# A change to a kernel

A Trainium2 kernel in Tile for eight cores. Each change is traced through the code before it is run; then its result is given, and at the end why.

## The inputs

From the reference program:

~~~python
D_MODEL = 2048
BATCH = 1
SEQ = 256
DEPTH = 1
A_HEADS = 16
A_HEAD_DIM = 128
A_PATTERNS = ((128, 1), (512, 4), (2048, 16))
A_BLOCK = 128
A_WIDTH = A_HEADS * A_HEAD_DIM
B_HEADS = 16
Q_LORA = 512
KV_LORA = 512
QK_NOPE = 128
QK_ROPE = 64
V_HEAD = 128
ROPE_THETA = 10000.0
Q_BLOCK = 128
N_KEYS = 128
N_EXPERTS = N_KEYS * N_KEYS
PEER_HEADS = 8
PEER_QDIM = 256
PEER_TOPK = 16
PEER_CHUNK = 128
LN_EPS = 1e-5
RMS_EPS = 1e-6
ALPHA = (2.0 * DEPTH) ** 0.25
BETA = (8.0 * DEPTH) ** -0.25
NEG = -1e30
IN_SIZES = (A_WIDTH, A_WIDTH, A_WIDTH, Q_LORA, KV_LORA, QK_ROPE, 2 * D_MODEL)
IN_WIDTH = sum(IN_SIZES)
IN_SPLITS = tuple(int(v) for v in np.cumsum(IN_SIZES)[:-1])
kernel_name = 'hybrid_dilated_mla_peer_deepnorm'
~~~

The reference program's inputs, by name, type and shape, before any split over the cores:

~~~text
x: bfloat16 [1, 256, 2048]
w_in: bfloat16 [1, 2048, 11328]
b_gates: bfloat16 [1, 4096]
a_w_out: bfloat16 [1, 2048, 2048]
mla_q_norm: bfloat16 [1, 512]
mla_w_uq: bfloat16 [1, 512, 3072]
mla_kv_norm: bfloat16 [1, 512]
mla_w_ukv: bfloat16 [1, 512, 4096]
mla_w_out: bfloat16 [1, 2048, 2048]
w_out: bfloat16 [1, 2048, 2048]
ln1_g: bfloat16 [1, 2048]
ln1_b: bfloat16 [1, 2048]
peer_w_query: bfloat16 [1, 2048, 2048]
peer_sub_keys_1: bfloat16 [1, 128, 128]
peer_sub_keys_2: bfloat16 [1, 128, 128]
peer_expert_down: bfloat16 [1, 16384, 2048]
peer_expert_up: bfloat16 [1, 16384, 2048]
ln2_g: bfloat16 [1, 2048]
ln2_b: bfloat16 [1, 2048]
~~~

## The kernel

This version passes the check below.

~~~python
import math
import ml_dtypes
import numpy as np
import concourse.bass as bass
import concourse.tile as tile
from concourse import mybir
F32 = mybir.dt.float32
BF = mybir.dt.bfloat16
F16 = mybir.dt.float16
U16 = mybir.dt.uint16
ALU = mybir.AluOpType
AF = mybir.ActivationFunctionType
AX = mybir.AxisListType
GROUPS = [list(range(8))]
ALPHA = 2.0 ** 0.25
KB = 1024
_CORES = ("core_a", "core_b", "hbm")
def input_shard_spec():
    return {
        "a_w_out": (None, None, _CORES),
        "mla_w_uq": (None, None, _CORES),
        "mla_w_ukv": (None, None, _CORES),
        "mla_w_out": (None, None, _CORES),
        "w_out": (None, _CORES, None),
        "peer_w_query": (None, None, _CORES),
        "peer_expert_down": (None, _CORES, None),
        "peer_expert_up": (None, _CORES, None),
    }
def _alibi_tables():
    out = np.zeros((8, 128, 2, 2, 384), dtype=ml_dtypes.bfloat16)
    i = np.arange(256)[:, None]
    j = np.arange(256)[None, :]
    d = i - j
    cnt = ((d >= 0) & (d <= 128)).astype(np.float64)
    cnt += (d >= 0) & (d % 4 == 0)
    cnt += (d >= 0) & (d % 16 == 0)
    for head in range(16):
        slope = 2.0 ** (-8.0 * (head + 1) / 16)
        val = np.where(cnt > 0, -slope * d + np.log(np.maximum(cnt, 0.5)), -1e30)
        hi = val.astype(ml_dtypes.bfloat16)
        lo = np.where(cnt > 0, val - hi.astype(np.float64), 0.0).astype(ml_dtypes.bfloat16)
        for part, m in enumerate((hi, lo)):
            out[head // 2, :, part, head % 2, 0:128] = m[0:128, 0:128]
            out[head // 2, :, part, head % 2, 128:384] = m[128:256, :]
    return out.reshape(8, 128, 1536)
def _rope_table():
    half = 32
    inv = (np.float32(10000.0) ** (-np.arange(half, dtype=np.float32) / half)).astype(np.float32)
    ang = np.arange(256, dtype=np.float32)[:, None] * inv[None, :]
    c = np.cos(ang).T.astype(np.float32)
    s = np.sin(ang).T.astype(np.float32)
    swap = np.zeros((64, 64), np.float32)
    for m in range(64):
        swap[(m + 32) % 64, m] = 1.0
    return np.concatenate(
        [np.concatenate([c, c], 0), np.concatenate([-s, s], 0), swap], 1
    )
def kernel(tc: tile.TileContext, ins: dict, outs: list) -> None:
    nc = tc.nc
    v, sc, te, gp, sy = nc.vector, nc.scalar, nc.tensor, nc.gpsimd, nc.sync
    pid = sy.partition_id()
    pidv = v.partition_id()
    with (
        tc.sbuf_pool(name="arena", bufs=1) as ar,
        tc.sbuf_pool(name="small", bufs=1) as sm,
        tc.sbuf_pool(name="work", bufs=2) as wk,
        tc.psum_pool(name="pmm", bufs=4) as pmm,
        tc.psum_pool(name="plg", bufs=2) as plg,
        tc.psum_pool(name="ptp", bufs=2) as ptp,
    ):
        def at(off, shape, dt, name):
            return ar.tile(shape, dt, name=name, offset=int(off))
        bump = {"p": 36 * KB}
        slots = {}
        def early(shape, dt, name):
            size = int(np.prod(shape[1:])) * mybir.dt.size(dt)
            size = -(-size // 32) * 32
            t = at(bump["p"], shape, dt, name)
            bump["p"] += size
            assert bump["p"] <= 64 * KB, name
            return t
        def early2(shape, dt, name):
            n, offs = slots.setdefault(name, [0, []])
            if n < 2:
                offs.append(bump["p"])
                t = early(shape, dt, f"{name}{n}")
            else:
                t = at(offs[n % 2], shape, dt, f"{name}{n}")
            slots[name][0] += 1
            return t
        def rsqrt(y, x, tmp):
            I32 = mybir.dt.int32
            v.tensor_scalar(tmp.bitcast(I32), x.bitcast(I32), 1, None, op0=ALU.logical_shift_right)
            v.tensor_scalar(y.bitcast(I32), tmp.bitcast(I32), -1.0, 1597463007.0, op0=ALU.mult, op1=ALU.add)
            for _ in range(3):
                v.scalar_tensor_tensor(tmp, y, -0.5, y, op0=ALU.mult, op1=ALU.mult)
                v.tensor_tensor(tmp, tmp, x, op=ALU.mult)
                v.scalar_tensor_tensor(y, tmp, 1.5, y, op0=ALU.add, op1=ALU.mult)
        def mm(name="mm"):
            return pmm.tile([128, 512], F32, name="mm")
        def lg():
            return plg.tile([128, 512], F32, name="lg")
        def xchg(out, in_, **word):
            with tc.collective(replica_groups=GROUPS, shared_outs=[out], sems=1) as cc:
                (s,) = cc.sems
                cc.remote_dma_broadcast_einops(out, in_, remote_sem=s, **word)
                cc.wait_inc(s, 16, acquire=[out])
        def load_rows(t, src):
            src = src.rearrange("(k p) c -> p k c", p=128)
            return [lambda k=k: sy.dma_start(out=t[:, k : k + 2], in_=src[:, k : k + 2]) for k in range(0, 16, 2)]
        stack = tc.manual_schedule(
            engines={mybir.EngineType.PE, mybir.EngineType.DVE, mybir.EngineType.Activation, mybir.EngineType.SP}
        )
        stack.__enter__()
        identf = sm.tile([128, 128], F32, name="identf")
        gp.memset(identf[:], 0.0)
        gp.affine_select(
            out=identf[:], in_=identf[:], compare_op=ALU.not_equal, fill=1.0, base=0,
            pattern=[[-1, 128]], channel_multiplier=1,
        )
        identb = sm.tile([128, 128], BF, name="identb")
        identh = sm.tile([128, 128], F16, name="identh")
        onesf = sm.tile([128, 128], F32, name="onesf")
        gp.memset(onesf[:], 1.0 / 2048)
        onesb = sm.tile([128, 2], BF, name="onesb")
        gp.memset(onesb[:], 1.0)
        cmask = sm.tile([128, 128], BF, name="cmask")
        gp.memset(cmask[:], 0.0)
        gp.affine_select(
            out=cmask[:], in_=cmask[:], compare_op=ALU.is_ge, fill=-1e30, base=0,
            pattern=[[-1, 128]], channel_multiplier=1,
        )
        iota16 = sm.tile([128, 16], F16, name="iota16")
        gp.iota(iota16[:], pattern=[[1, 16]], base=0, channel_multiplier=0, allow_small_or_imprecise_dtypes=True)
        xn = at(0, [128, 8, 512], BF, "xn")
        xs = ins["x"][0].rearrange("(c j) (a d) -> a j c d", j=32, a=4)
        for a in range(4):
            (sy if a % 2 == 0 else sc).dma_start(out=xn[32 * a : 32 * a + 32], in_=xs[a])
        w_in = ins["w_in"][0]
        def load_win(t, col, eng=sy):
            src = w_in[:, col].rearrange("(a b j q) c -> a q j b c", a=4, b=8, q=2)
            for a in range(4):
                for q in range(2):
                    eng.dma_start(out=t[32 * a : 32 * a + 32, :, q, :], in_=src[a, q])
        wc = at(96 * KB, [128, 8, 2, 128], BF, "wc")
        load_win(wc[:], bass.ds(pid * 128 + 6144, 128))
        wkr = at(100 * KB, [128, 8, 2, 64], BF, "wkr")
        wqk = [at((102 + 8 * m) * KB, [128, 8, 2, 256], BF, f"wqk{m}") for m in range(2)]
        wv = at(118 * KB, [128, 8, 2, 256], BF, "wv")
        wg = [at((126 + 8 * m) * KB, [128, 8, 2, 256], BF, f"wg{m}") for m in range(2)]
        vrow = sm.tile([4, 128], BF, name="vrow")
        nrow = sm.tile([8, 128], BF, name="nrow")
        gp.dma_start(out=nrow[0:4, :], in_=ins["mla_q_norm"][0].rearrange("(k p) -> k p", k=4))
        gp.dma_start(out=nrow[4:8, :], in_=ins["mla_kv_norm"][0].rearrange("(k p) -> k p", k=4))
        load_win(wkr[:], slice(7168, 7232), gp)
        load_win(wqk[0][:], bass.ds(pid * 256, 256))
        lrow = sm.tile([32, 256], BF, name="lrow")
        for n, nm in enumerate(("ln1_g", "ln1_b", "ln2_g", "ln2_b")):
            sy.dma_start(
                out=lrow[8 * n : 8 * n + 8, :].rearrange("b (a i) -> b a i", a=4),
                in_=ins[nm][0].rearrange("(a b i) -> b a i", a=4, b=8),
            )
        for hf in range(2):
            sy.dma_start(
                out=vrow[2 * hf : 2 + 2 * hf, :],
                in_=ins["b_gates"][0][bass.ds(pid * 256 + 2048 * hf, 256)].rearrange("(m p) -> m p", m=2),
            )
        load_win(wqk[1][:], bass.ds(pid * 256 + 2048, 256))
        load_win(wv[:], bass.ds(pid * 256 + 4096, 256))
        ed = ins["peer_expert_down"][0].rearrange("(e c j) (a d) -> e a j c d", c=4, j=32, a=4)
        EdT, nats = {}, {}
        def load_ed(et):
            nat = at((152, 156, 184, 188)[et % 4] * KB, [128, 4, 512], BF, f"nat{et}")
            for a in range(4):
                sy.dma_start(out=nat[32 * a : 32 * a + 32], in_=ed[et, a])
            nats[et] = nat
        abias = at(149 * KB, [128, 1536], BF, "abias")
        ab_d = nc.inline_tensor(_alibi_tables(), name="c_alibi")
        sy.dma_start(out=abias[:], in_=ab_d[:][bass.ds(pid, 1)].rearrange("o p f -> (o p) f"))
        uq = at(142 * KB, [128, 4, 384], BF, "uq")
        sy.dma_start(out=uq[:], in_=ins["mla_w_uq"][0].rearrange("(k p) c -> p k c", p=128))
        rope_d = nc.inline_tensor(_rope_table(), name="c_rope")
        rope = early([64, 576], F32, "rope")
        sy.dma_start(out=rope[:], in_=rope_d[:])
        ropec, ropes, swp = rope[:, 0:256], rope[:, 256:512], rope[:, 512:576]
        load_ed(0)
        ukv = at(145 * KB, [128, 4, 512], BF, "ukv")
        sy.dma_start(out=ukv[:], in_=ins["mla_w_ukv"][0].rearrange("(k p) c -> p k c", p=128))
        load_win(wg[0][:], bass.ds(pid * 256 + 7232, 256))
        load_ed(1)
        load_win(wg[1][:], bass.ds(pid * 256 + 7232 + 2048, 256))
        load_ed(2)
        load_ed(3)
        awo = at(64 * KB, [128, 16, 256], BF, "awo")
        mwo = at(72 * KB, [128, 16, 256], BF, "mwo")
        wout = at(80 * KB, [128, 2, 2048], BF, "wout")
        wq = at(88 * KB, [128, 8, 2, 256], BF, "wq")
        krows = sm.tile([128, 2, 128], BF, name="krows")
        wq_s = ins["peer_w_query"][0].rearrange("(a b j q) c -> a j b (q c)", a=4, b=8, q=2)
        after = {
            3: load_rows(awo, ins["a_w_out"][0]),
            7: load_rows(mwo, ins["mla_w_out"][0]),
            8: [
                lambda k=k, q=q: sy.dma_start(
                    out=wout[:, k, q : q + 512], in_=ins["w_out"][0][128 * k : 128 * k + 128, q : q + 512]
                )
                for q in range(0, 2048, 512)
                for k in range(2)
            ],
            13: [lambda m=m: sy.dma_start(out=krows[:, m, :], in_=ins[f"peer_sub_keys_{m + 1}"][0]) for m in range(2)]
            + [
                lambda a=a, b=b: sy.dma_start(
                    out=wq[32 * a : 32 * a + 32, b : b + 4].rearrange("p b q c -> p b (q c)"), in_=wq_s[a][:, b : b + 4]
                )
                for a in range(4)
                for b in range(0, 8, 4)
            ],
        }
        for f in after[3]:
            f()
        chunks = {"n": 0, "limit": 9}
        def blocks(out, lo, src):
            v.transpose(
                out[:].rearrange("p b t q -> p b (t q)").bitcast(F32)[:, :, lo : lo + 32],
                src.bitcast(F32).rearrange("p (b j) -> p b j", j=32),
            )
        def tr_to(n):
            tr(max(0, n - chunks["n"]))
        def tr(n):
            for _ in range(n):
                et, c = divmod(chunks["n"], 4)
                if et >= chunks["limit"]:
                    return
                if c == 0:
                    EdT[et] = at(4 * et * KB, [128, 8, 128, 2], BF, f"EdT{et}")
                blocks(EdT[et], 32 * c, nats[et][:, c, :])
                chunks["n"] += 1
                if c == 3 and et + 4 < 16:
                    load_ed(et + 4)
                    for f in after.get(et + 4, ()):
                        f()
        xT = at(160 * KB, [128, 8, 256, 2], BF, "xT")
        for c in range(8):
            blocks(xT, 32 * c, xn[:, c, :])
        v.tensor_copy(identb[:], identf[:])
        vecs = sm.tile([128, 76], F32, name="vecs")
        pst = ptp.tile([128, 1024], BF, name="tp")
        te.transpose(pst[:, 0:8], nrow[:], identb[0:8, 0:8])
        v.tensor_copy(vecs[:, 68:76], pst[:, 0:8])
        gown = sm.tile([128, 1], F32, name="gown")
        v.tensor_copy(gown[:], vecs[:, bass.ds(pidv + 68, 1)])
        bgh = sm.tile([128, 4], F32, name="bgh")
        TILES = [(b, q) for b in range(8) for q in range(2)]
        def proj(out, w, lo, width):
            for n, (b, q) in enumerate(TILES):
                te.matmul(out, w[:, b, q, lo : lo + width], xT[:, b, :, q], start=n == 0, stop=n == 15)
        csend = early([128, 130], F32, "csend")
        ps = mm()
        proj(ps[:, 0:256], wc, 0, 128)
        sc.activation(csend[:, 0:128].bitcast(F16), ps[:, 0:256], AF.Identity, scale=gown[:, 0:1])
        sqc = early([128, 256], BF, "sqc")
        sc.activation(sqc[:], ps[:, 0:256], AF.Square)
        qT = early([128, 2, 256], F16, "qT")
        kT = early([128, 2, 256], F16, "kT")
        vA = early([128, 2, 256], F16, "vA")
        crecv = early([128, 8, 130], F32, "crecv")
        for hh in range(2):
            ps = mm()
            proj(ps[:, 0:256], wqk[0], 128 * hh, 128)
            sc.activation(qT[:, hh, :], ps[:, 0:256], AF.Copy, scale=128.0 ** -0.5)
            if hh == 1:
                ps = lg()
                for t in range(2):
                    te.matmul(
                        ps[:, t : t + 1], sqc[:, 128 * t : 128 * t + 128], onesb[:, 0:1], start=True, stop=True
                    )
                v.tensor_copy(csend[:, 128:130], ps[:, 0:2])
                xchg(crecv[:], csend[:], repeat="R p f -> S p R f")
                v.tensor_copy(identh[:], identf[:])
                sel16f = sm.tile([128, 16], F32, name="sel16f")
                v.tensor_reduce(
                    sel16f[:], identf[:].rearrange("p (r t) -> p t r", t=16), axis=AX.X, op=ALU.add
                )
                sel16 = sm.tile([128, 16], F16, name="sel16")
                v.tensor_copy(sel16[:], sel16f[:])
                tpv = ptp.tile([128, 1024], BF, name="tp")
                te.transpose(tpv[:, 64:68], vrow[:], identb[0:4, 0:4])
                for q in range(2):
                    te.transpose(tpv[:, 32 * q : 32 * q + 32], lrow[:, q::2], identb[0:32, 0:32])
                v.tensor_scalar(bgh[:], tpv[:, 64:68], 0.5, None, op0=ALU.mult)
                v.tensor_copy(
                    vecs[:, 0:64].rearrange("p (n b q) -> p q n b", n=4, q=2),
                    tpv[:, 0:64].rearrange("p (q n b) -> p q n b", q=2, n=4),
                )
                xown = sm.tile([128, 16, 32], F32, name="xown")
                for it in range(2):
                    for q in range(2):
                        v.tensor_scalar(
                            xown[:].rearrange("p (b q) (i t) -> p q i b t", q=2, i=2)[:, q, it],
                            xT[:, :, bass.ds(pidv * 16 + 128 * it, 16), q], ALPHA, None, op0=ALU.mult,
                        )
        for hh in range(2):
            ps = mm()
            proj(ps[:, 0:256], wqk[1], 128 * hh, 128)
            sc.copy(kT[:, hh, :], ps[:, 0:256])
        for t in range(2):
            ps = mm()
            for n, (b, q) in enumerate(TILES):
                te.matmul(
                    ps[:, 0:256], xT[:, b, 128 * t : 128 * t + 128, q], wv[:, b, q, :], start=n == 0, stop=n == 15
                )
            sc.copy(vA[:, t, :], ps[:, 0:256])
        crec = [crecv[:, r, 0:128].bitcast(F16) for r in range(8)]
        ab = abias[:].rearrange("p (s h c) -> p s h c", s=2, h=2)
        asend = sm.tile([128, 2, 256], F16, name="asend")
        bsend = sm.tile([128, 2, 256], F16, name="bsend")
        qn = early([128, 2, 256], F16, "qn")
        kn = early([128, 2, 256], F16, "kn")
        qr = early([64, 2, 256], F16, "qr")
        krr = early([64, 256], F16, "krr")
        vB = early([128, 2, 256], F16, "vB")
        rms = early([128, 2, 2], F32, "rms")
        rsc = early([128, 2], F32, "rsc")
        units = [(br, hh, it) for br in "AB" for hh in range(2) for it in range(2)]
        state = {}
        def step1(u):
            br, hh, it = units[u]
            L = 128 * (it + 1)
            tk = slice(128 * it, 128 * it + 128)
            ps = lg()
            m = wk.tile([128, 4], F32, name="sm_m")
            if br == "A":
                lo = 0 if it == 0 else 128
                te.matmul(ps[:, 0:L], qT[:, hh, tk], kT[:, hh, 0:L], start=True, stop=False)
                te.matmul(ps[:, 0:L], identb[:], ab[:, 0, hh, lo : lo + L], start=False, stop=False)
                te.matmul(ps[:, 0:L], identb[:], ab[:, 1, hh, lo : lo + L], start=False, stop=True)
                scale = 1.0
            else:
                te.matmul(ps[:, 0:L], qn[:, hh, tk], kn[:, hh, 0:L], start=True, stop=False)
                te.matmul(ps[:, 0:L], qr[:, hh, tk], krr[:, 0:L], start=False, stop=False)
                te.matmul(ps[:, L - 128 : L], identb[:], cmask[:], start=False, stop=True)
                scale = rsc[:, it : it + 1]
            v.reduce_max(m[:, 0:1], ps[:, 0:L], axis=AX.X)
            v.tensor_scalar(m[:, 1:2], m[:, 0:1], scale, -1.0, op0=ALU.mult, op1=ALU.mult)
            e = early2([128, 256], F32, "sm_e")
            sc.activation(e[:, 0:L], ps[:, 0:L], AF.Exp, bias=m[:, 1:2], scale=scale, accum_out=m[:, 2:3])
            state[u] = [m, e]
        def step2(u):
            br, hh, it = units[u]
            L = 128 * (it + 1)
            m, e = state[u]
            v.reciprocal(m[:, 3:4], m[:, 2:3])
            p = early2([128, 256], F16, "sm_p")
            v.tensor_scalar(p[:, 0:L], e[:, 0:L], m[:, 3:4], None, op0=ALU.mult)
            state[u] = p
        def step3(u):
            br, hh, it = units[u]
            L = 128 * (it + 1)
            p = state[u]
            tp = ptp.tile([128, 1024], F16, name="tp")
            for jt in range(it + 1):
                te.transpose(tp[:, 128 * jt : 128 * jt + 128], p[:, 128 * jt : 128 * jt + 128], identh[:])
            pt = early2([128, 256], F16, "sm_pt")
            sc.copy(pt[:, 0:L], tp[:, 0:L])
            state[u] = pt
        def step4(u):
            br, hh, it = units[u]
            pt = state[u]
            vt, out = (vA, asend) if br == "A" else (vB, bsend)
            ps = mm()
            for jt in range(it + 1):
                te.matmul(
                    ps[:, 0:128], vt[:, jt, 128 * hh : 128 * hh + 128], pt[:, 128 * jt : 128 * jt + 128],
                    start=jt == 0, stop=jt == it,
                )
            v.tensor_copy(out[:, hh, 128 * it : 128 * it + 128], ps[:, 0:128])
        krf = early([64, 256], F32, "krf")
        qrf = early([64, 512], F32, "qrf")
        rt1 = early([64, 512], F32, "rt1")
        rkb = early([128, 256], F32, "rkb")
        def rope_apply(out, src, w, tmp):
            n = w // 256
            ps = mm()
            te.matmul(ps[0:64, 0:w], swp, src, start=True, stop=True)
            def rest():
                v.tensor_tensor(
                    tmp.rearrange("p (n t) -> p n t", n=n), ps[0:64, 0:w].rearrange("p (n t) -> p n t", n=n),
                    ropes.unsqueeze(1).to_broadcast([64, n, 256]), op=ALU.mult,
                )
                v.tensor_tensor(
                    src.rearrange("p (n t) -> p n t", n=n), src.rearrange("p (n t) -> p n t", n=n),
                    ropec.unsqueeze(1).to_broadcast([64, n, 256]), op=ALU.mult,
                )
                v.tensor_tensor(out, src, tmp, op=ALU.add)
            later.append(rest)
        def f_kr():
            ps = mm()
            proj(ps[0:64, 0:256], wkr, 0, 64)
            sc.copy(krf[:], ps[0:64, 0:256])
        diag = early([128, 256], F32, "diag")
        def f_rms():
            ss = early([128, 2, 2], F32, "ss")
            v.tensor_reduce(
                ss[:], crecv[:, :, 128:130].rearrange("p (g r) t -> p g t r", g=2), axis=AX.X, op=ALU.add,
            )
            rmt = early([128, 2, 2], F32, "rmt")
            v.tensor_scalar(ss[:], ss[:], 1.0 / 512, 1e-6, op0=ALU.mult, op1=ALU.add)
            flat = lambda t: t[:].rearrange("p a b -> p (a b)")
            rsqrt(flat(rms), flat(ss), flat(rmt))
            v.tensor_scalar(rsc[:], rms[:, 0, :], 192.0 ** -0.5, None, op0=ALU.mult)
            for t in range(2):
                v.tensor_scalar(
                    diag[:, 128 * t : 128 * t + 128], identf[:], rms[:, 1, t : t + 1], 2048.0,
                    op0=ALU.mult, op1=ALU.mult,
                )
        def f_qr():
            ps = mm()
            for hh in range(2):
                for k in range(4):
                    te.matmul(
                        ps[0:64, 256 * hh : 256 * hh + 256], uq[:, k, 192 * hh + 128 : 192 * hh + 192],
                        crec[k], start=k == 0, stop=k == 3,
                    )
            sc.copy(qrf[:], ps[0:64, :])
        def f_rkb():
            ps = mm()
            te.matmul(ps[:, 0:256], onesf[:], diag[:], start=True, stop=True)
            sc.copy(rkb[:], ps[:, 0:256])
        def f_qn(hh):
            ps = mm()
            for k in range(4):
                te.matmul(ps[:, 0:256], uq[:, k, 192 * hh : 192 * hh + 128], crec[k], start=k == 0, stop=k == 3)
            sc.copy(qn[:, hh, :], ps[:, 0:256])
        def f_kn(hh):
            ps = mm()
            for k in range(4):
                te.matmul(ps[:, 0:256], ukv[:, k, 256 * hh : 256 * hh + 128], crec[4 + k], start=k == 0, stop=k == 3)
            later.append(lambda: v.tensor_tensor(kn[:, hh, :], ps[:, 0:256], rkb[:], op=ALU.mult))
        ukv_v = ukv[:].rearrange("p k (h c) -> p k h c", h=2)
        def f_v(t):
            ps = mm()
            for k in range(4):
                te.matmul(
                    ps[:, 0:256].rearrange("p (h c) -> p h c", h=2), crec[4 + k][:, 128 * t : 128 * t + 128],
                    ukv_v[:, k, :, 128:256], start=k == 0, stop=k == 3,
                )
            sc.activation(vB[:, t, :], ps[:, 0:256], AF.Copy, scale=rms[:, 1, t : t + 1])
        gates = sm.tile([128, 4, 256], F16, name="gates")
        later = []
        def f_gate(n):
            hf, m = divmod(n, 2)
            ps = mm()
            proj(ps[:, 0:256], wg[hf], 128 * m, 128)
            th = early2([128, 256], F32, "th")
            sc.activation(th[:], ps[:, 0:256], AF.Tanh, bias=bgh[:, n : n + 1], scale=0.5)
            later.append(lambda: v.tensor_scalar(gates[:, n, :], th[:], 0.5, 0.5, op0=ALU.mult, op1=ALU.add))
        def f_rope():
            rope_apply(qr[:].rearrange("p h t -> p (h t)"), qrf[:], 512, rt1[:])
            rope_apply(krr[:], krf[:], 256, rt1[:, 0:256])
        wo_out = []
        def f_ya(m):
            if m == 0:
                wo_out.append(mm())
            ps = wo_out[0]
            for k in range(16):
                te.matmul(
                    ps[:, 256 * m : 256 * m + 256], awo[:, k, 128 * m : 128 * m + 128],
                    arecv[:, k // 2, 256 * (k % 2) : 256 * (k % 2) + 256], start=k == 0, stop=k == 15,
                )
        fill = [
            [f_kr], [f_qr, f_rkb, lambda: f_qn(0), lambda: f_qn(1), f_rope],
            [lambda: f_kn(0), lambda: f_kn(1), lambda: f_v(0)], [lambda: f_v(1), lambda: f_gate(0)],
            [lambda: f_gate(1)], [lambda: f_gate(2)], [lambda: f_gate(3)], [], [lambda: f_ya(0)], [],
        ]
        arecv = at(168 * KB, [128, 8, 512], F16, "arecv")
        brecv = at(176 * KB, [128, 8, 512], F16, "brecv")
        f_rms()
        for u in range(10):
            if 1 <= u <= 8:
                step2(u - 1)
            if u < 8:
                step1(u)
            now, later[:] = list(later), []
            if u in (5, 8, 9):
                step4(u - 2)
            if u == 5:
                xchg(arecv[:], asend[:].rearrange("p h t -> p (h t)"), repeat="R p f -> S p R f")
            if u < 9:
                for f in fill[u]:
                    f()
            tr((0, 0, 1, 2, 2, 2, 3, 4, 2, 0)[u])
            for f in now:
                f()
            if 2 <= u < 8 and u != 5:
                step4(u - 2)
            if 1 <= u <= 8:
                step3(u - 1)
            tr((0, 2, 1, 2, 2, 2, 3, 4, 0, 0)[u])
        xchg(brecv[:], bsend[:].rearrange("p h t -> p (h t)"), repeat="R p f -> S p R f")
        def small(off, shape, dt, name):
            return at(off * KB, shape, dt, name)
        warm = sm.tile([128, 1], F32, name="warm")
        sc.activation(warm[:], onesf[:, 0:1], AF.Sqrt)
        f_ya(1)
        iot = at(140 * KB, [128, 128, 16], F16, "iot")
        gp.iota(iot[:], pattern=[[1, 128], [0, 16]], base=0, channel_multiplier=0, allow_small_or_imprecise_dtypes=True)
        gv = gates[:].rearrange("p (h m) t -> p h m t", h=2)
        ps = wo_out[0]
        tA = small(128, [128, 2, 256], F32, "tA")
        v.tensor_tensor(tA[:], ps[:].rearrange("p (m t) -> p m t", m=2), gv[:, 0], op=ALU.mult)
        chunks["limit"] = 16
        tr_to(36)
        tT = small(132, [128, 2, 256], F16, "tT")
        mr = []
        yb = [mm(), mm()]
        def f_yb(it, m):
            for k in range(16):
                te.matmul(
                    yb[it][:, 128 * m : 128 * m + 128], mwo[:, k, 128 * m : 128 * m + 128],
                    brecv[:, k // 2, 256 * (k % 2) + 128 * it : 256 * (k % 2) + 128 * it + 128],
                    start=k == 0, stop=k == 15,
                )
        f_yb(0, 0)
        f_yb(0, 1)
        f_yb(1, 0)
        for it in range(2):
            tk = slice(128 * it, 128 * it + 128)
            tB = small(130 + it, [128, 2, 128], F32, f"tB{it}")
            v.tensor_tensor(tB[:], yb[it][:, 0:256].rearrange("p (m t) -> p m t", m=2), gv[:, 1, :, tk], op=ALU.mult)
            v.tensor_tensor(tT[:, :, tk], tA[:, :, tk], tB[:], op=ALU.add)
            ms = small(144 + 4 * it, [128, 8, 2, 4, 32], F16, f"ms{it}")
            for a in range(4):
                ps = mm()
                for k in range(2):
                    te.matmul(ps[:], tT[:, k, tk], wout[:, k, 512 * a : 512 * a + 512], start=k == 0, stop=k == 1)
                src = ps[:].rearrange("p (b j q) -> p b q j", j=32, q=2)
                if a % 2 == 0:
                    sc.copy(ms[:, :, :, a, :], src)
                else:
                    v.tensor_copy(ms[:, :, :, a, :], src)
            if it == 0:
                f_yb(1, 1)
            r = small(160 + 4 * it, [128, 2048], F16, f"mr{it}")
            xchg(r[:], ms[:].rearrange("p b q a j -> p (b q a j)"), rearrange="R (S t) f -> S (R t) f")
            mr.append(r)
            tr_to(42 if it == 0 else 48)
        KT = sm.tile([128, 2, 128], BF, name="KT")
        tp = ptp.tile([128, 1024], BF, name="tp")
        for m in range(2):
            te.transpose(tp[:, 128 * m : 128 * m + 128], krows[:, m, :], identb[:])
        v.tensor_copy(KT[:].rearrange("p m k -> p (m k)"), tp[:, 0:256])
        def norm_sums(r, r2off, svoff, name):
            r2 = small(r2off, [128, 16, 16], F32, f"r2_{name}")
            sv = small(svoff, [128, 32], F32, f"sv_{name}")
            sc.activation(r2[:], r[:], AF.Square)
            v.tensor_reduce(sv[:, 0:16], r[:].rearrange("p b t -> p t b"), axis=AX.X, op=ALU.add)
            v.tensor_reduce(sv[:, 16:32], r2[:].rearrange("p b t -> p t b"), axis=AX.X, op=ALU.add)
            return r2, sv
        def norm_apply(r, r2, sv, mvoff, n, name, last):
            mv = small(mvoff, [128, 4, 16], F32, f"mv_{name}")
            ps = lg()
            te.matmul(ps[:, 0:32], onesf[:], sv[:], start=True, stop=True)
            v.tensor_copy(mv[:, 0, :], ps[:, 0:16])
            v.tensor_tensor(mv[:, 2, :], mv[:, 0, :], mv[:, 0, :], op=ALU.mult)
            v.scalar_tensor_tensor(mv[:, 2, :], ps[:, 16:32], 1e-5, mv[:, 2, :], op0=ALU.add, op1=ALU.subtract)
            sc.activation(mv[:, 3, :], mv[:, 2, :], AF.Sqrt)
            g = vecs[:, 32 * n : 32 * n + 16].unsqueeze(2).to_broadcast([128, 16, 16])
            bvec = vecs[:, 32 * n + 16 : 32 * n + 32].unsqueeze(2).to_broadcast([128, 16, 16])
            v.tensor_tensor(r[:], r[:], mv[:, 0:1, :].to_broadcast([128, 16, 16]), op=ALU.subtract)
            v.tensor_tensor(r2[:], r[:], g, op=ALU.mult)
            v.reciprocal(mv[:, 3, :], mv[:, 3, :])
            v.tensor_tensor(r2[:], r2[:], mv[:, 3:4, :].to_broadcast([128, 16, 16]), op=ALU.mult)
            last(r2, bvec)
        h32 = sm.tile([128, 2, 16, 16], F32, name="h32")
        xown_v = xown[:].rearrange("p b (i t) -> p b i t", i=2)
        hT = []
        for it in range(2):
            ps = lg()
            for b in range(16):
                te.matmul(
                    ps[:, 16 * b : 16 * b + 16], mr[it][:, 128 * b : 128 * b + 128], sel16[:], start=True, stop=True
                )
            rowt = small(133 + it, [128, 16, 16], F32, f"rowt{it}")
            v.tensor_tensor(
                rowt[:], ps[:, 0:256].rearrange("p (b t) -> p b t", b=16), xown_v[:, :, it, :], op=ALU.add,
            )
            hs = small(139 + 0.5 * it, [128, 16, 16], F16, f"hs{it}")
            r2, sv = norm_sums(rowt, 135 + it, 137 + it, f"a{it}")
            def ln1_last(tmp, bvec, hs=hs):
                v.tensor_tensor(hs[:], tmp[:], bvec, op=ALU.add)
            norm_apply(rowt, r2, sv, 137.25 + it, 0, f"a{it}", ln1_last)
            h = small(168 + 4 * it, [128, 8, 16, 16], F16, f"hT{it}")
            xchg(
                h[:].rearrange("p r b t -> p r (b t)"), hs[:].rearrange("p b t -> p (b t)"), repeat="R p f -> S p R f"
            )
            v.tensor_tensor(
                h32[:, it], r2[:], vecs[:, 16:32].unsqueeze(2).to_broadcast([128, 16, 16]), op=ALU.add
            )
            hT.append(h)
            tr_to(56 if it == 0 else 64)
        def query(it):
            base = 128 + 6 * it
            qs = small(base, [128, 2, 128], F16, f"qs{it}")
            ps = mm()
            for m in range(2):
                for n, (b, q) in enumerate(TILES):
                    te.matmul(
                        ps[:, 128 * m : 128 * m + 128].rearrange("p (r t) -> p r t", r=8),
                        wq[:, b, q, 128 * m : 128 * m + 128], hT[it][:, :, n, :], start=n == 0, stop=n == 15,
                    )
            sc.copy(qs[:].rearrange("p m t -> p (m t)"), ps[:, 0:256])
            return qs
        def scores(it, qs):
            base = 128 + 6 * it
            ps = lg()
            for m in range(2):
                te.matmul(ps[:, 128 * m : 128 * m + 128], qs[:, m, :], KT[:, m, :], start=True, stop=True)
            S0 = small(base + 1, [128, 2, 128], F32, f"S0{it}")
            sc.copy(S0[:].rearrange("p n k -> p (n k)"), ps[:, 0:256])
            S1 = small(base + 2, [128, 2, 128], F32, f"S1{it}")
            top = sm.tile([128, 2, 16], F32, name=f"top{it}")
            tix = sm.tile([128, 2, 16], U16, name=f"tix{it}")
            for n in range(2):
                v.max(top[:, n, 0:8], S0[:, n, :])
                v.max_index(tix[:, n, 0:8], top[:, n, 0:8], S0[:, n, :])
                v.match_replace(out=S1[:, n, :], in_to_replace=top[:, n, 0:8], in_values=S0[:, n, :], imm_value=-3.0e38)
                v.max(top[:, n, 8:16], S1[:, n, :])
                v.max_index(tix[:, n, 8:16], top[:, n, 8:16], S1[:, n, :])
            tixf = sm.tile([128, 2, 16], F16, name=f"tixf{it}")
            v.tensor_copy(tixf[:], tix[:])
            C0 = small(base + 3, [128, 16, 16], F32, f"C0{it}")
            v.tensor_tensor(
                C0[:], top[:, 0, :].unsqueeze(2).to_broadcast([128, 16, 16]),
                top[:, 1, :].unsqueeze(1).to_broadcast([128, 16, 16]), op=ALU.add,
            )
            C1 = small(base + 4, [128, 256], F32, f"C1{it}")
            ts = sm.tile([128, 16], F32, name=f"ts{it}")
            pos = sm.tile([128, 16], U16, name=f"pos{it}")
            cf = C0[:].rearrange("p a b -> p (a b)")
            v.max(ts[:, 0:8], cf)
            v.max_index(pos[:, 0:8], ts[:, 0:8], cf)
            v.match_replace(out=C1[:], in_to_replace=ts[:, 0:8], in_values=cf, imm_value=-3.0e38)
            v.max(ts[:, 8:16], C1[:])
            v.max_index(pos[:, 8:16], ts[:, 8:16], C1[:])
            return tixf, ts, pos
        def decode(it, tixf, ts, pos):
            base = 128 + 6 * it
            rinfo = sm.tile([128, 3, 16], F16, name=f"rinfo{it}")
            gz = sm.tile([128, 4], F32, name=f"gz{it}")
            ge = sm.tile([128, 16], F32, name=f"ge{it}")
            v.tensor_scalar(gz[:, 0:1], ts[:, 0:1], -1.0, None, op0=ALU.mult)
            sc.activation(ge[:], ts[:], AF.Exp, bias=gz[:, 0:1], accum_out=gz[:, 1:2])
            pu = sm.tile([128, 2, 16], U16, name=f"pu{it}")
            pf = sm.tile([128, 2, 16], F16, name=f"pf{it}")
            v.tensor_scalar(pu[:, 0], pos[:], 4, None, op0=ALU.logical_shift_right)
            v.tensor_scalar(pu[:, 1], pos[:], 15, None, op0=ALU.bitwise_and)
            v.tensor_copy(pf[:], pu[:])
            eq = small(base + 5, [128, 2, 16, 16], F16, f"eq{it}")
            v.tensor_tensor(
                eq[:], pf[:].unsqueeze(3).to_broadcast([128, 2, 16, 16]),
                iota16[:].unsqueeze(1).unsqueeze(1).to_broadcast([128, 2, 16, 16]), op=ALU.is_equal,
            )
            v.tensor_tensor(eq[:], eq[:], tixf[:].unsqueeze(2).to_broadcast([128, 2, 16, 16]), op=ALU.mult)
            with nc.allow_low_precision("one-hot pick of an integer below 128"):
                v.tensor_reduce(rinfo[:, 0:2, :], eq[:], axis=AX.X, op=ALU.add)
            v.reciprocal(gz[:, 2:3], gz[:, 1:2])
            v.tensor_scalar(rinfo[:, 2, :], ge[:], gz[:, 2:3], None, op0=ALU.mult)
            return rinfo
        def route(it, rinfo):
            rsend = sm.tile([16, 8, 48], F16, name=f"rsend{it}")
            tp = ptp.tile([128, 1024], F16, name="tp")
            for q in range(3):
                te.transpose(tp[0:16, 128 * q : 128 * q + 128], rinfo[:, q, :], identh[:])
            v.tensor_copy(
                rsend[:].rearrange("k s (q t) -> k s q t", q=3),
                tp[0:16, 0:384].rearrange("k (q s t) -> k s q t", q=3, s=8),
            )
            rrecv = sm.tile([128, 48], F16, name=f"rrecv{it}")
            xchg(rrecv[:], rsend[:], rearrange="R p S f -> S (R p) f")
            return rrecv
        def onehots(it, rrecv):
            oh2 = small(144, [128, 128, 16], F16, f"oh2{it}")
            oh1 = small(148, [128, 128, 16], F16, f"oh1{it}")
            def rb(q):
                return rrecv[:, 16 * q : 16 * q + 16].unsqueeze(1).to_broadcast([128, 128, 16])
            v.tensor_tensor(oh2[:], rb(1), iot[:], op=ALU.is_equal)
            v.tensor_tensor(oh1[:], rb(0), iot[:], op=ALU.is_equal)
            v.tensor_tensor(oh1[:], oh1[:], rb(2), op=ALU.mult)
            return oh2, oh1
        def gate_matrix(it, oh2, oh1):
            gs = small(176 + 4 * it, [128, 8, 16, 16], F16, f"gs{it}")
            for tg in range(4):
                ps = mm()
                for u in range(4):
                    t = 4 * tg + u
                    te.matmul(ps[:, 128 * u : 128 * u + 128], oh2[:, :, t], oh1[:, :, t], start=True, stop=True)
                src = ps[:].rearrange("p (u s i) -> p s i u", u=4, s=8)
                dst = gs[:, :, :, 4 * tg : 4 * tg + 4]
                if tg % 2 == 0:
                    sc.copy(dst, src)
                else:
                    v.tensor_copy(dst, src)
            G = small(184 + 4 * it, [128, 8, 16, 16], F16, f"G{it}")
            xchg(
                G[:].rearrange("p r i t -> p r (i t)"), gs[:].rearrange("p s i t -> p s (i t)"),
                rearrange="R p S f -> S p R f",
            )
            return G
        AT = [small(160 + 4 * it, [128, 16, 8, 16], F16, f"AT{it}") for it in range(2)]
        Eu = {}
        def load_up(lo, hi):
            for et in range(lo, hi):
                off = 96 + 4 * et if et < 8 else 64 + 4 * (et - 8)
                Eu[et] = at(off * KB, [128, 2048], BF, f"Eu{et}")
                for q in range(0, 2048, 1024):
                    sy.dma_start(
                        out=Eu[et][:, q : q + 1024],
                        in_=ins["peer_expert_up"][0][128 * et : 128 * et + 128, q : q + 1024],
                    )
        def down(it, g, after_first=lambda: None):
            ps = mm()
            for et in range(4 * g, 4 * g + 4):
                o = ps[:, 128 * (et % 4) : 128 * (et % 4) + 128].rearrange("p (r t) -> p r t", r=8)
                for n, (b, q) in enumerate(TILES):
                    te.matmul(o, EdT[et][:, b, :, q], hT[it][:, :, n, :], start=n == 0, stop=n == 15)
                if et == 4 * g:
                    after_first()
            sc.activation(AT[it][:, 4 * g : 4 * g + 4].rearrange("p e r t -> p (e r t)"), ps[:], AF.Gelu)
        def weigh(it, G):
            Gv = G[:].rearrange("p r i t -> p i r t")
            for q in range(4):
                d = AT[it][:, 4 * q : 4 * q + 4]
                v.tensor_tensor(d, d, Gv[:, 4 * q : 4 * q + 4], op=ALU.mult)
        def up(it, a, ys, u):
            ps = mm()
            for et in range(16):
                te.matmul(
                    ps[:], AT[it][:, et].rearrange("p r t -> p (r t)"), Eu[et][:, 512 * a : 512 * a + 512],
                    start=et == 0, stop=et == 15,
                )
            sc.copy(ys[:, :, :, u, :], ps[:].rearrange("p (b j q) -> p b q j", j=32, q=2))
        def send(it, a0, n, ys):
            yr = small(176 + 4 * it + a0, [128, 512 * n], F16, f"yr{it}{a0}")
            xchg(yr[:], ys[:].rearrange("p b q a j -> p (b q a j)"), rearrange="R (S t) f -> S (R t) f")
            return yr
        def gather(it, a0, n, yr, rfin):
            ps = lg()
            pr = slice(32 * a0, 32 * a0 + 32 * n)
            for b in range(16):
                te.matmul(
                    ps[pr, 16 * b : 16 * b + 16], yr[:, 32 * n * b : 32 * n * b + 32 * n], sel16[:],
                    start=True, stop=True, tile_position=(0, 32 * a0),
                )
            v.scalar_tensor_tensor(
                rfin[pr], h32[pr, it], ALPHA, ps[pr, 0:256].rearrange("p (b t) -> p b t", b=16),
                op0=ALU.mult, op1=ALU.add,
            )
        out_v = outs[0][0].rearrange("(i r t) (a f) -> i a t r f", i=2, r=8, a=8)
        def ln2(it, rfin, r2, sv):
            base = 128 + 4 * it
            oT = small(base + 3, [128, 4, 2, 16, 2], BF, f"oT{it}")
            def last(tmp, bvec):
                for q in range(2):
                    v.tensor_tensor(
                        oT[:].rearrange("p c s t q -> p q s c t")[:, q],
                        tmp[:].rearrange("p (s c q) t -> p q s c t", s=2, q=2)[:, q],
                        bvec.rearrange("p (s c q) t -> p q s c t", s=2, q=2)[:, q], op=ALU.add,
                    )
            norm_apply(rfin, r2, sv, base + 2.25, 1, f"b{it}", last)
            oN = small(base + 3.5, [128, 256], BF, f"oN{it}")
            v.transpose(oN[:].bitcast(F32), oT[:].rearrange("p c s t q -> p (c s t q)").bitcast(F32))
            return oN
        def finish(it, oN):
            orc = small(184 + 4 * it, [128, 8, 256], BF, f"orc{it}")
            xchg(orc[:], oN[:], repeat="R p f -> S p R f")
            for a in range(8):
                (sy if it == 0 or a % 2 == 0 else sc).dma_start(out=out_v[it, a], in_=orc[16 * a : 16 * a + 16])
        load_up(0, 8)
        qs0 = query(0)
        got = {}
        down(0, 0, lambda: got.update(a=scores(0, qs0)))
        tr(64)
        qs1 = query(1)
        load_up(8, 16)
        down(0, 1)
        ri0 = decode(0, *got["a"])
        down(0, 2, lambda: got.update(r=route(0, ri0)))
        down(0, 3, lambda: got.update(b=scores(1, qs1)))
        oh = onehots(0, got["r"])
        down(1, 0)
        ri1 = decode(1, *got["b"])
        G0 = gate_matrix(0, *oh)
        down(1, 1, lambda: got.update(r=route(1, ri1)))
        weigh(0, G0)
        down(1, 2)
        oh = onehots(1, got["r"])
        down(1, 3, lambda: got.update(g=gate_matrix(1, *oh)))
        G1 = got["g"]
        sc.activation(warm[:], onesf[:, 0:1], AF.Sqrt)
        ys = small(168, [128, 8, 2, 4, 32], F16, "ys0")
        for a in range(4):
            up(0, a, ys, a)
            if a == 0:
                weigh(1, G1)
        yr = send(0, 0, 4, ys)
        rf = [small(128 + 4 * it, [128, 16, 16], F32, f"rfin{it}") for it in range(2)]
        ysa = small(172, [128, 8, 2, 2, 32], F16, "ys1a")
        up(1, 0, ysa, 0)
        gather(0, 0, 4, yr, rf[0])
        r2, sv = norm_sums(rf[0], 129, 130, "b0")
        up(1, 1, ysa, 1)
        yra = send(1, 0, 2, ysa)
        oN = ln2(0, rf[0], r2, sv)
        ysb = small(174, [128, 8, 2, 1, 32], F16, "ys1b")
        up(1, 2, ysb, 0)
        yrb = send(1, 2, 1, ysb)
        finish(0, oN)
        gather(1, 0, 2, yra, rf[1])
        ysc = small(175, [128, 8, 2, 1, 32], F16, "ys1c")
        up(1, 3, ysc, 0)
        yrc = send(1, 3, 1, ysc)
        gather(1, 2, 1, yrb, rf[1])
        gather(1, 3, 1, yrc, rf[1])
        r2, sv = norm_sums(rf[1], 133, 134, "b1")
        oN = ln2(1, rf[1], r2, sv)
        finish(1, oN)
        stack.__exit__(None, None, None)
~~~

## The check

Each version is built for the chip and then run in the instruction-level simulator with its race detector on. The run must end, and the outputs must be finite and agree with the reference within bounds. A version can fail by a data race, a semaphore race, a deadlock, NaN or inf, wrong values, a read of memory that it has not written, or a refusal by the build. The simulator fills memory that was never written with NaN and refuses most reads of bytes that still belong to an earlier tile. Tile gives a tile its slot at its first write; tiles of one tag take their slots in the order in which the code first writes them, while other ready work may be reordered; a deadlock over slots is found when the kernel is built.

## Change 1, to the kernel above

~~~diff
--- before.py
+++ after.py
@@ -534,7 +534,7 @@
                 for k in range(2):
                     te.matmul(ps[:], tT[:, k, tk], wout[:, k, 512 * a : 512 * a + 512], start=k == 0, stop=k == 1)
                 src = ps[:].rearrange("p (b j q) -> p b q j", j=32, q=2)
-                if a % 2 == 0:
+                if it == 1 or a % 2 == 0:
                     sc.copy(ms[:, :, :, a, :], src)
                 else:
                     v.tensor_copy(ms[:, :, :, a, :], src)
@@ -543,7 +543,6 @@
             r = small(160 + 4 * it, [128, 2048], F16, f"mr{it}")
             xchg(r[:], ms[:].rearrange("p b q a j -> p (b q a j)"), rearrange="R (S t) f -> S (R t) f")
             mr.append(r)
-            tr_to(42 if it == 0 else 48)
         KT = sm.tile([128, 2, 128], BF, name="KT")
         tp = ptp.tile([128, 1024], BF, name="tp")
         for m in range(2):
@@ -573,7 +572,7 @@
             last(r2, bvec)
         h32 = sm.tile([128, 2, 16, 16], F32, name="h32")
         xown_v = xown[:].rearrange("p b (i t) -> p b i t", i=2)
-        hT = []
+        hT, r2s = [], []
         for it in range(2):
             ps = lg()
             for b in range(16):
@@ -593,11 +592,13 @@
             xchg(
                 h[:].rearrange("p r b t -> p r (b t)"), hs[:].rearrange("p b t -> p (b t)"), repeat="R p f -> S p R f"
             )
+            r2s.append(r2)
+            hT.append(h)
+        tr_to(42)
+        for it in range(2):
             v.tensor_tensor(
-                h32[:, it], r2[:], vecs[:, 16:32].unsqueeze(2).to_broadcast([128, 16, 16]), op=ALU.add
-            )
-            hT.append(h)
-            tr_to(56 if it == 0 else 64)
+                h32[:, it], r2s[it][:], vecs[:, 16:32].unsqueeze(2).to_broadcast([128, 16, 16]), op=ALU.add
+            )
         def query(it):
             base = 128 + 6 * it
             qs = small(base, [128, 2, 128], F16, f"qs{it}")
@@ -623,8 +624,11 @@
             for n in range(2):
                 v.max(top[:, n, 0:8], S0[:, n, :])
                 v.max_index(tix[:, n, 0:8], top[:, n, 0:8], S0[:, n, :])
+                tr(1)
                 v.match_replace(out=S1[:, n, :], in_to_replace=top[:, n, 0:8], in_values=S0[:, n, :], imm_value=-3.0e38)
+                tr(1)
                 v.max(top[:, n, 8:16], S1[:, n, :])
+                tr(1)
                 v.max_index(tix[:, n, 8:16], top[:, n, 8:16], S1[:, n, :])
             tixf = sm.tile([128, 2, 16], F16, name=f"tixf{it}")
             v.tensor_copy(tixf[:], tix[:])
@@ -637,10 +641,14 @@
             ts = sm.tile([128, 16], F32, name=f"ts{it}")
             pos = sm.tile([128, 16], U16, name=f"pos{it}")
             cf = C0[:].rearrange("p a b -> p (a b)")
+            tr(2)
             v.max(ts[:, 0:8], cf)
+            tr(1)
             v.max_index(pos[:, 0:8], ts[:, 0:8], cf)
             v.match_replace(out=C1[:], in_to_replace=ts[:, 0:8], in_values=cf, imm_value=-3.0e38)
+            tr(1)
             v.max(ts[:, 8:16], C1[:])
+            tr(1)
             v.max_index(pos[:, 8:16], ts[:, 8:16], C1[:])
             return tixf, ts, pos
         def decode(it, tixf, ts, pos):
@@ -779,18 +787,16 @@
         qs0 = query(0)
         got = {}
         down(0, 0, lambda: got.update(a=scores(0, qs0)))
+        qs1 = query(1)
+        down(0, 1, lambda: got.update(i=decode(0, *got["a"])))
         tr(64)
-        qs1 = query(1)
         load_up(8, 16)
-        down(0, 1)
-        ri0 = decode(0, *got["a"])
-        down(0, 2, lambda: got.update(r=route(0, ri0)))
-        down(0, 3, lambda: got.update(b=scores(1, qs1)))
+        down(0, 2, lambda: got.update(r=route(0, got["i"])))
+        down(0, 3, lambda: got.update(a=scores(1, qs1)))
         oh = onehots(0, got["r"])
-        down(1, 0)
-        ri1 = decode(1, *got["b"])
+        down(1, 0, lambda: got.update(i=decode(1, *got["a"])))
         G0 = gate_matrix(0, *oh)
-        down(1, 1, lambda: got.update(r=route(1, ri1)))
+        down(1, 1, lambda: got.update(r=route(1, got["i"])))
         weigh(0, G0)
         down(1, 2)
         oh = onehots(1, got["r"])
~~~

### Trace

1. The diff, hunk by hunk.
   - Hunk 1: for `it == 1`, all four `ms1` evacuations go to `sc.copy`. It touches `ms1` and the `mm` banks.
   - Hunk 2: `tr_to(42 if it == 0 else 48)` leaves the `ms`/`mr` loop.
   - Hunks 3 and 4: the `h32` adds move to a second loop reading `r2s[it]`. `tr_to(56/64)` goes, and `tr_to(42)` stands between the loops.
   - Hunks 5 and 6: `tr(1)` and `tr(2)` calls inside `scores`, touching `EdT`, `nats` and the DMAs issued from `tr`.
   - Hunk 7: `query(1)` moves ahead of `tr(64)`, `decode(0)` moves inside `down(0, 1)`, `decode(1)` moves inside `down(1, 0)`, and the keys of `got` change.

2. Hunk 1. `sc.copy(ms[:, :, :, a, :], src)` reads fp32 PSUM and writes F16 in SBUF. The Trainium skill states that ScalarE reads PSUM and writes SBUF, and the even `a` already used this form. The 512 elements match on both sides. For `it == 1`, `ms1` has its four quarters written by one engine, and the `xchg` then reads the tile, so tracked dependencies order it. This place closes.

3. Hunk 2 removes transposes, and `tr` does more than transpose. On a finished group it runs
   `if c == 3 and et + 4 < 16: load_ed(et + 4)` and `for f in after.get(et + 4, ()): f()`.
   So the removed calls also issued DMAs. The keys of `after` are 3, 7, 8 and 13. Key 3 is called directly at the start. Key 7 fires when `et = 3` ends (count 16), key 8 when `et = 4` ends (count 20), and key 13 when `et = 9` ends, which is chunk index 39 (count 40).

4. The count is now run by hand. In the unit loop, u = 0 gives 0 + 0, u = 1 gives 0 + 2, u = 2 gives 1 + 1, u = 3, 4 and 5 give 2 + 2 each, u = 6 gives 3 + 3, u = 7 gives 4 + 4, u = 8 gives 2 + 0 and u = 9 gives 0. The sum is 2 + 2 + 12 + 6 + 8 + 2 = 32. The limit of 9 groups (36 chunks) is not reached. Then `chunks["limit"] = 16` and `tr_to(36)` runs `tr(4)`, ending at 36. Chunks 0 to 35 are done, which are groups 0 to 8. Group 8 ended with `load_ed(12)` and `after.get(12, ())`, which is empty. Group 9 has not begun.

5. Question: who writes `krows` before its first read? The tile is made by `krows = sm.tile([128, 2, 128], BF, name="krows")`. Its only writer is in `after[13]`: `sy.dma_start(out=krows[:, m, :], in_=ins[f"peer_sub_keys_{m + 1}"][0])`. Its reader is
   `te.transpose(tp[:, 128 * m : 128 * m + 128], krows[:, m, :], identb[:])`,
   directly after the `ms`/`mr` loop.
   - Before the change: in trip `it = 0`, `tr_to(42)` took the count from 36 to 42, passing chunk 39. The `krows` DMAs were issued there, ahead of the transposes.
   - After the change: the loop holds no `tr` call, so the count is still 36 when the transposes are traced. The next call is `tr_to(42)`, after the whole first LN1 loop.
   Both `m = 0` and `m = 1` therefore read `krows` before any instruction has written it. Dependencies are tracked from program order, so the later DMA becomes a write after the read; nothing makes the transposes wait for it. Following the tile's slot rule, at that read the tile has not even had a first write to give it a slot. This is certain on every schedule.

6. Consequence downstream. `KT` is copied from `tp[:, 0:256]` and feeds `te.matmul(ps[...], qs[:, m, :], KT[:, m, :])` in `scores`. If the read went through, never-written bytes (NaN in the simulator) would enter every score. The read of unwritten memory comes before any such spread.

7. The other member of `after[13]` is `wq`. `query(0)` is its first reader and stands after `tr_to(42)`, which passes 40, so its eight DMAs are traced first. `wq` spans 88 to 96 KiB, and `load_up(8, 16)` writes 64 to 96 KiB; `query(1)` now comes before it, as the new text places `qs1 = query(1)` above `tr(64)` and `load_up(8, 16)`. Closed.

8. Hunks 3 and 4. `r2_a0` lies at 135 KiB and `r2_a1` at 136 KiB, 1 KiB each. In trip 1, `rowt1` is at 134, `sv_a1` at 138, `mv_a1` at 138.25, and `hs1` at 139.5. None covers 135 to 136, so `r2s[0]` still holds its values at the late add. The first overwriter is `S0` of `scores(1)` at 135, well after it. Closed.

9. Hunks 5 and 6. `tr_to(42)` gives 42; `scores(0)` adds 2 × 3 + 2 + 1 + 1 + 1 = 11, reaching 53. `tr(64)` completes to 64 and returns at `et >= 16`. `down(0, 0)` needs groups 0 to 3 and `down(0, 1)` groups 4 to 7, all below group 9; `down(0, 2)` and `down(0, 3)` need 8 to 15, complete after `tr(64)`. In `scores(1)` each `tr` returns at once. `nat` slots at 184 and 188 KiB are finished before `G0` and `G1`. The inserted transposes use only `EdT` and `nat`, disjoint from S0, S1, C0 and C1.

10. Hunk 7. The `after_first` callbacks run at trace time within `down`, so `got["i"]` exists before `route(0, got["i"])`, and `got["a"]` from `scores(1)` exists before `decode(1, *got["a"])`. `eq0` at 133 to 134 KiB and `qs1` at 134 to 134.5 do not overlap. `decode` takes no PSUM. Closed.

11. Weighing: one finding, certain and met early. Two PE transposes read `krows` while its load has been moved behind them through the count inside `tr`. The forecast is a read of memory never written; the build could conceivably stop at it first as a tile without a first write, but the fault remains that same read.

Verdict before the run: it reads memory that it has not written, or goes out of bounds (chance of passing: 3 in 100).

### Result

The version produced NaN or inf.

~~~text
concourse.bass_interp.WorkerFailure: Worker process crashed during simulation: 1 (exit code 1), 2 (exit code 1), 3 (exit code 1), 4 (exit code 1), 5 (exit code 1), 6 (exit code 1), 7 (exit code 1), 8 (exit code 1)
Worker 1 raised bass_rust.NonfiniteError: tp_1054 has 32768 nan elements, 100%
(The other workers' errors are in this exception's `raised`, and on stderr.)
~~~

## Trying a fix

Step 5 already found this fault. The 32768 NaN elements of `tp_1054` are 128 partitions by the 256 columns that the two `krows` transposes write, 100% of them. The repair must issue the `krows` loads before those transposes; key 8 fires at count 20, in the unit loop.

~~~diff
--- before.py
+++ after.py
@@ -207,7 +207,7 @@
                 for q in range(0, 2048, 512)
                 for k in range(2)
-            ],
-            13: [lambda m=m: sy.dma_start(out=krows[:, m, :], in_=ins[f"peer_sub_keys_{m + 1}"][0]) for m in range(2)]
-            + [
+            ]
+            + [lambda m=m: sy.dma_start(out=krows[:, m, :], in_=ins[f"peer_sub_keys_{m + 1}"][0]) for m in range(2)],
+            13: [
                 lambda a=a, b=b: sy.dma_start(
                     out=wq[32 * a : 32 * a + 32, b : b + 4].rearrange("p b q c -> p b (q c)"), in_=wq_s[a][:, b : b + 4]
~~~

The count reaches 20 during `u = 6`, so both halves of `krows` are written before the transposes and Tile makes these wait for the DMAs. `krows` has its own slot in `sm`, so no space is added and no overlap arises. `wq` stays under key 13, which fires in `tr_to(42)` before `query(0)`. The main risk is a second fault hidden in the moved `h32`, `decode` or transpose work; steps 8 to 10 found none. Chance of passing: 90 in 100.

The patched version passed the check.

The pass confirms that tracing the `krows` loads before the transposes removes the NaN; the patched version was not run on a chip. The patch cures the fault and keeps every line of change 1. It gives up only the late place of the two loads, which now stand ahead of later `nat` loads on the SP queue. Moving the `KT` block below `tr_to(42)` should mend it too (not run). No run tested any hunk alone.

## Why change 1 failed

The rule is in the code: `tr` also issues DMAs. When a group ends it runs `load_ed(et + 4)` and then the entries of `after.get(et + 4, ())`, so a load is traced only once its chunk is. Before change 1, the first trip's `tr_to(42 if it == 0 else 48)` passed chunk 39 and so protected the transposes.

On a chip the fault harms as well (not run): `KT` would be built from whatever bytes SBUF held, never from the sub-keys, so every score in `scores` would be wrong.

The trace in hindsight. The forecast named the right fault, but the verdict named the wrong kind of failure: it expected a refused read of memory never written, and the run reported NaN instead. Step 5 decided the fault, resting on the counts of steps 3 and 4, which hold. The result settles the doubt of step 11: the build did not stop at a tile without a first write; the program ran and the transposes' output was NaN, as step 6 foresaw for a read that went through. The pass of the patched version agrees with steps 7 to 10, which closed the other places.

To carry over. When a change removes or moves calls to a helper that also issues loads at certain counts, recount the trigger and check that each load it fires is still traced before the first reader of its tile.
